# A change to a kernel

A Trainium2 kernel in raw Bass. Each change is traced through the code before it is run; then its result is given, and at the end why.

## The inputs

From the reference program:

~~~python
D_MODEL = 1024
BATCH = 1
SEQ = 512
DEPTH = 2
RMS_EPS = 1e-6
LN_EPS = 1e-5
MIX_WIDTH = D_MODEL
POOL_WIDTH = MIX_WIDTH // 2
POOL_WINDOWS = (2, 4, 8, 16)
POOL_GROUPS = len(POOL_WINDOWS)
POOL_GROUP_DIM = POOL_WIDTH // POOL_GROUPS
SSM_WIDTH = MIX_WIDTH - POOL_WIDTH
SSM_GROUP_DIM = 16
SSM_GROUPS = SSM_WIDTH // SSM_GROUP_DIM
SSM_STATE = 64
DT_MIN = 0.001
DT_MAX = 0.1
CONV_CHANNELS = D_MODEL
CONV_KERNEL = 31
N_EVEN = (DEPTH + 1) // 2
N_ODD = DEPTH // 2
HEAD_DIM = 64
D_FF = 2816
ROPE_THETA = 10000.0
NORM_EPS = 1e-6
NEG_INF = -1e30
A_HEADS = 4
A_VDIM = 2 * HEAD_DIM
A_OUT = A_HEADS * A_VDIM
A_QBLOCK = 128
A_SIZES = (2 * A_HEADS * HEAD_DIM, 2 * A_HEADS * HEAD_DIM, A_OUT)
A_COLS = sum(A_SIZES)
B_HEADS = 8
B_DIM = B_HEADS * HEAD_DIM
B_W_RANK = 64
B_A_RANK = 64
B_G_RANK = 128
B_GN_EPS = 64e-5
B_SIZES = (B_DIM, B_DIM, B_DIM, B_W_RANK, B_A_RANK, B_G_RANK)
B_COLS = sum(B_SIZES)
AB_COLS = A_COLS + B_COLS
C_HEADS = 8
C_KV_GROUPS = 2
CMP_BLOCK = 32
def setup_inputs(seed=0):
    out = dict(first_inputs(seed))
    for name, value in second_inputs(seed + 1).items():
        if name != "x":
            out[name + "_2"] = value
    return out
def setup_inputs(seed=0):
    import zlib
    import numpy as np
    out = dict(_drawn_inputs(seed))
    spreads = {}
    factors = {'ssm_a_re': 64.0,
     'conv_ln_b': 4.896,
     'ffa_norm_2': 4.165,
     'ffb_norm_2': 5.979,
     'diff_subln_2': 21.805,
     'rwkv_a0_2': 3.754,
     'rwkv_kk_2': 5.02,
     'rwkv_ka_2': 2.889,
     'rwkv_lnw_2': 33.538,
     'rwkv_lnb_2': 34.207,
     'nsa_pe_k_2': 64.0,
     'nsa_pe_v_2': 34.576,
     'mlstm_conv_b_2': 64.0,
     'mlstm_ig_b_2': 64.0,
     'mlstm_norm_2': 64.0,
     'final_norm_2': 7.474,
     'ssm_b_re': 2.973,
     'ssm_b_im': 2.998,
     'ssm_c_re': 2.967,
     'ssm_c_im': 2.964,
     'cd_w_in_2': 4.65,
     'cd_w_out_2': 3.624,
     'nsa_w1_k_2': 8.0,
     'nsa_w2_k_2': 8.0,
     'nsa_w1_v_2': 5.131,
     'nsa_w2_v_2': 3.847,
     'mlstm_conv_w_2': 8.0,
     'mlstm_fg_b_2': 8.0}
    for name, (base, spread) in spreads.items():
        noise = np.random.default_rng([zlib.crc32(name.encode()), seed]).standard_normal(out[name].shape)
        drawn = base * np.exp(spread * noise) if base else spread * noise
        out[name] = jnp.asarray(drawn.astype(out[name].dtype))
    for name, factor in factors.items():
        out[name] = (out[name] * factor).astype(out[name].dtype)
    return out
~~~

## The kernel

This version passes the check below. Parts that the changes do not touch are left out, as marked.

~~~python
from contextlib import ExitStack
import math
import numpy as np
import concourse.bass as bass
from concourse import mybir
F32 = mybir.dt.float32
FR = mybir.dt.float32r
I32 = mybir.dt.int32
ACT = mybir.ActivationFunctionType
ALU = mybir.AluOpType
AX = mybir.AxisListType.X
MUL, ADD, SUB, MAX, MIN = ALU.mult, ALU.add, ALU.subtract, ALU.max, ALU.min
P = 128
T = 512
NT = T // P
# ... lines 16 to 34 left out
CONSTS = [
    ("ident", 128), ("ones", 128), ("invpos", 64), ("mask16", 16), ("sign", 1), ("bones", 128), ("rot", 128), ("cos", 512), ("sin", 512),
    ("ccos", 31), ("csin", 31), ("negmask", 128), ("cmpmask", 4 * 32), ("cmprow", 4),
# ... lines 38 to 45 left out
class Count:
    def __init__(self, sem):
        self.sem, self.n, self.value = sem, 0, {}
    def up(self, *names, by=1):
        self.n += by
        for name in names:
            self.value[name] = self.n
        return self.sem, by
# ... lines 54 to 57 left out
    def now(self):
# ... lines 59 to 67 left out
    def wait_ge(self, sem, value):
        if value > self.met.get(sem.name, 0):
            self.met[sem.name] = value
            self.e.wait_ge(sem, value)
class Done:
    def then_inc(self, sem, by):
        return self
class Counting:
    def wait_ge(self, sem, value):
        return None
# ... lines 78 to 83 left out
    def activation(self, out, in_, func, bias=0.0, scale=1.0, accum_out=None):
        return Done()
# ... lines 86 to 109 left out
class Kernel:
    def __init__(self, nc, io, ctx):
# ... lines 112 to 122 left out
        before = (nc.sbuf_base + 31) // 32 * 32
# ... lines 124 to 127 left out
        mem = self.mem = ctx.enter_context(nc.sbuf_tensor("mem", [P, self.total], F32))
# ... lines 129 to 153 left out
        self.weights, self.first = weight_order(io)
# ... lines 155 to 163 left out
        self.P, self.V, self.A, self.G = (self.counts[n] for n in "PVAG")
# ... lines 165 to 178 left out
    def cc(self, name, i=0, n=None):
        n = dict(CONSTS)[name] if n is None else n
        return self.cst[:, CC[name] + i:CC[name] + i + n]
# ... lines 182 to 186 left out
    def take(self, w, name, emptied_by, bank=None):
        if bank is None:
            bank = self.cycle[self.at % len(self.cycle)]
            self.at += 1
        if bank in self.held:
            count, last = self.held[bank]
            w.wait_ge(*count[last])
        self.held[bank] = (emptied_by, name)
        self.bank[name] = bank
        return self.ps[:, bank, :]
# ... lines 197 to 201 left out
    def __init__(self, K, top=0):
        self.K, self.top = K, top
# ... lines 204 to 214 left out
def weight_order(io):
    out, first = [], {}
# ... lines 217 to 223 left out
    first[0] = len(out)
# ... lines 225 to 228 left out
    first[1] = len(out)
# ... lines 230 to 233 left out
    def swiglu(s, n, i):
        first[s] = len(out)
# ... lines 236 to 243 left out
    first[4] = len(out)
# ... lines 245 to 251 left out
    first[7] = len(out)
# ... lines 253 to 256 left out
    nsa = [(io["nsa_w1"][kv, c], 1024, False) for kv in range(2) for c in range(4)]
# ... lines 258 to 264 left out
    return out, first
def b(ap, shape, at):
    return ap.unsqueeze(at).to_broadcast(shape)
# ... lines 268 to 276 left out
def tt(w, out, a, b, op, *names):
    w.wait_ge(*w.own.now)
    w.e.tensor_tensor(out, a, b, op).then_inc(*w.own.up(*names))
def ts(w, out, a, s0, s1, op0, op1, *names):
    w.wait_ge(*w.own.now)
    if op1 is None:
        w.e.tensor_scalar(out, a, s0, None, op0).then_inc(*w.own.up(*names))
    else:
        w.e.tensor_scalar(out, a, s0, s1, op0, op1).then_inc(*w.own.up(*names))
def stt(w, out, a, s, b, op0, op1, *names):
    w.wait_ge(*w.own.now)
    w.e.scalar_tensor_tensor(out=out, in0=a, scalar=s, in1=b, op0=op0, op1=op1).then_inc(*w.own.up(*names))
def recip(w, out, a, *names):
    w.wait_ge(*w.own.now)
    w.e.reciprocal(out, a).then_inc(*w.own.up(*names))
def copy(w, out, a, *names):
    w.wait_ge(*w.own.now)
    w.e.tensor_copy(out, a).then_inc(*w.own.up(*names))
def memset(w, out, value, *names):
    w.wait_ge(*w.own.now)
    w.e.memset(out, value).then_inc(*w.own.up(*names))
def reduce(w, out, a, op, *names):
    w.wait_ge(*w.own.now)
    w.e.tensor_reduce(out, a, AX, op).then_inc(*w.own.up(*names))
def scan(w, out, a, b, init, op0, op1, *names):
    w.wait_ge(*w.own.now)
    w.e.tensor_tensor_scan(out, a, b, init, op0, op1).then_inc(*w.own.up(*names))
def act(w, out, a, func, *names, bias=0.0, scale=1.0, accum_out=None):
    w.wait_ge(*w.own.now)
    if accum_out is None:
        w.e.activation(out, a, func, bias=bias, scale=scale).then_inc(*w.own.up(*names))
    else:
        w.e.activation(out, a, func, bias=bias, scale=scale, accum_out=accum_out).then_inc(*w.own.up(*names))
def weights_hi(K, w, upto):
    K_A = K.A
    while K.made_hi < min(upto, len(K.weights)):
        c = K.made_hi
        n = K.weights[c][1]
        w.wait_ge(*K.counts[f"raw{c % NR}"][c])
        if c >= NH:
            w.wait_ge(*K.P["w", c - NH])
        w.e.activation(K.wts[c % NH].h[:, 0:n], K.raws[c % NR][:, 0:n], ACT.Copy).then_inc(*K_A.up(("w", c)))
        K.made_hi += 1
def weights_lo(K, w, upto):
    while K.made_lo_v < min(upto, len(K.weights)):
        c = K.made_lo_v
        n, gpsimd = K.weights[c][1:]
        if not gpsimd:
            t = K.wts[c % NH].cols(0, n)
            w.wait_ge(*K.A["w", c])
            w.e.tensor_tensor(t.l, K.raws[c % NR][:, 0:n], t.hf, SUB).then_inc(*K.V.up(("w", c)))
        K.made_lo_v += 1
# ... lines 329 to 342 left out
def linear(K, w, name, n_out, kt, xs, ready, emptied_by, banks=None):
    for o in range(n_out):
        acc = K.take(w, (name, o), emptied_by, bank=banks and banks[o])
# ... lines 346 to 355 left out
def linear_tok(K, w, name, n, xs, ready, emptied_by):
    accs = [K.take(w, (name, t), emptied_by) for t in range(NT)]
    for k0 in range(0, 8, 2):
        c, ap = next_weights(K, w)
        for k in (k0, k0 + 1):
            count, event = ready(k)
            w.wait_ge(*count[event])
            for t in range(NT):
                done = mm3(w.e, accs[t][:, 0:n], xs[k].cols(t * P, P), ap.cols((k - k0) * n, n), k == 0, k == 7)
        ends = [(name, t) for t in range(NT)] if k0 == 6 else []
# ... lines 366 to 375 left out
def square_scalar(K, w, s, k, ss, sq, scale=1.0):
    if k > 2:
        w.wait_ge(*K.G["ss", s, k - 2])
    w.e.activation(sq[k % 2] if k else ss, K.x[:, k, :], ACT.Square, scale=scale).then_inc(*K.A.up(("sq", s, k)))
def square_gpsimd(K, w, s, k, ss, sq):
    if k:
        w.wait_ge(*K.A["sq", s, k])
        w.wait_ge(*K.G.now)
        w.e.tensor_tensor(ss, ss, sq[k % 2], ADD).then_inc(*K.G.up(("ss", s, k)))
def gained_scalar(K, w, s, k, gain):
    w.e.activation(K.h[k].h, K.x[:, k, :], ACT.Copy, scale=gain(k)).then_inc(*K.A.up(("h", s, k)))
# ... lines 387 to 391 left out
    acc = K.take(w, ("ms", s), K.V)
    w.wait_ge(*K.G["ss", s, 7])
    mm(w.e, acc, K.cc("ones"), ss, True, True).then_inc(*K.P.up(("ms", s)))
def norm_columns_tensor(K, w, s):
    acc = K.take(w, ("msT", s), K.V)
    for t in range(NT):
        done = mm(w.e, acc[:, t:t + 1], K.ss[:, t * P:(t + 1) * P], K.cc("ones", 0, 1), True, True)
    done.then_inc(*K.P.up(("msT", s)))
def rstd_vector(K, w, name, out, acc, scale, eps):
    w.wait_ge(*K.P[name])
    w.wait_ge(*K.V.now)
    w.e.tensor_scalar(out, acc, scale, eps, MUL, ADD).then_inc(*K.V.up(name))
    w.wait_ge(*K.V.now)
# ... lines 405 to 408 left out
def enter_vector(K, w, s, columns=False):
    weights_lo(K, w, K.first[s] + 3)
# ... lines 411 to 414 left out
def enter_scalar(K, w, s, columns=False):
    weights_hi(K, w, K.first[s] + 3)
# ... lines 417 to 419 left out
def final_tensor(K, w, s):
    acc = K.take(w, ("msT", s), K.V)
    w.wait_ge(*K.G["ss", s, 6])
    for t in range(NT):
        mm(w.e, acc[:, t:t + 1], K.ss[:, t * P:(t + 1) * P], K.cc("ones", 0, 1), t == 0, False)
    w.wait_ge(*K.A["sq", s, 7])
    for t in range(NT):
        done = mm(w.e, acc[:, t:t + 1], K.sq[1][:, t * P:(t + 1) * P], K.cc("ones", 0, 1), False, True)
    done.then_inc(*K.P.up(("msT", s)))
    acc = K.take(w, "final_factor", K.V)
    w.wait_ge(*K.V["final_spread"])
    mm(w.e, acc, K.cc("ones"), K.nb[0], True, True).then_inc(*K.P.up("final_factor"))
def final_vector(K, w, s, gain):
    rstd_vector(K, w, ("msT", s), K.rT, K.acc("msT", s)[:, 0:4], 1.0 / 1024, 1e-6)
    w.wait_ge(*K.A["rstd", ("msT", s)])
    tt(w, K.nb[0].rearrange("p (t n) -> p t n", t=NT), b(K.cc("ident"), [P, NT, P], 1), b(K.rT, [P, NT, P], 2), MUL,
# ... lines 436 to 451 left out
def out_vector(K, w, s, chunks, nxt, gain, factor=None):
# ... lines 453 to 471 left out
def out_gpsimd(K, w, s, chunks, nxt, summed=8):
# ... lines 473 to 522 left out
def even_tensor(K, w):
    E, e = K.even, w.e
# ... lines 525 to 527 left out
    for k in range(8):
        w.wait_ge(*K.A["sq", 0, k])
        for t in range(NT):
# ... lines 531 to 544 left out
        acc = K.take(w, ("InT", n), K.A, bank=3 + n % 3)
# ... lines 546 to 583 left out
    E = K.even
    acc = K.take(w, ("mixed", o), K.V, bank=4 + o)
# ... lines 586 to 589 left out
    E, e = K.even, w.e
# ... lines 591 to 601 left out
    E, e = K.even, w.e
    acc = K.take(w, ("s5", tl), K.A, bank=tl)
# ... lines 604 to 611 left out
def exp_small(w, E, out, in_, *names):
    t0, t1, t2 = E.v[6:9]
    ts(w, t0, in_, 1.0 / math.log(2.0), -126.0, MUL, MAX)
    ts(w, t0, t0, 126.0, 12582912.0, MIN, ADD)
    ts(w, t0, t0, -12582912.0, None, ADD, None)
    stt(w, t1, t0, -0.693359375, in_, MUL, ADD)
    stt(w, t1, t0, 2.12194440e-4, t1, MUL, ADD)
    ts(w, t1, t1, -0.7, 0.7, MAX, MIN)
    ts(w, t2, t1, 1.0 / 5040, None, MUL, None)
    for c in (1.0 / 720, 1.0 / 120, 1.0 / 24, 1.0 / 6, 0.5, 1.0):
        stt(w, t2, t2, c, t1, ADD, MUL)
    ts(w, E.v[12].bitcast(I32), t0, 127.0, 8388608.0, ADD, MUL)
    stt(w, out, t2, 1.0, E.v[12], ADD, MUL, *names)
def even_angles(K, w):
    E = K.even
# ... lines 627 to 631 left out
    ts(w, t0, t3, 1.0 / (2 * math.pi), 12582912.0, MUL, ADD)
    ts(w, t0, t0, -12582912.0, None, ADD, None)
    stt(w, t3, t0, -6.28125, t3, MUL, ADD)
    stt(w, t3, t0, -(2 * math.pi - 6.28125), t3, MUL, ADD)
    ts(w, t3, t3, 3.1415925, -3.1415925, MIN, MAX, "angle")
def even_factors(K, w):
    E = K.even
# ... lines 639 to 643 left out
    ts(w, nr, nr, -1.0, None, ADD, None)
# ... lines 645 to 649 left out
    recip(w, t0, t0)
# ... lines 651 to 659 left out
    E = K.even
# ... lines 661 to 675 left out
def even_inputs(K, w):
    E = K.even
# ... lines 678 to 688 left out
    ts(w, qi, qi, K.cc("sign"), -1.0, MUL, MUL)
    ts(w, pr, pr, K.cc("sign"), None, MUL, None)
    ts(w, pi, pi, -1.0, None, MUL, None)
# ... lines 692 to 703 left out
    E = K.even
# ... lines 705 to 732 left out
    E = K.even
# ... lines 734 to 749 left out
    E = K.even
    w.wait_ge(*K.P["even_u", o])
    acc, factor = positions(K.acc("even_u", o)), positions(K.rstd)
    tt(w, E.us[:, o, :].rearrange("p (j c) -> p j c", j=LC), acc, factor, MUL, ("even_u", o))
def even_z_vector(K, w, o):
    E = K.even
# ... lines 756 to 758 left out
    E = K.even
# ... lines 760 to 778 left out
def even_vector(K, w):
    E = K.even
    c = K.first[0]
# ... lines 782 to 792 left out
    tt(w, E.spread.rearrange("p (t n) -> p t n", t=NT), b(K.cc("ident"), [P, NT, P], 1), b(E.root, [P, NT, P], 2), MUL,
       "even_spread")
    w.wait_ge(*K.A["turn"])
    ts(w, E.turn, E.turn, -1.0, math.pi / 2, MUL, ADD, "quarter")
# ... lines 797 to 865 left out
    E = K.even
# ... lines 867 to 869 left out
    E = K.even
# ... lines 871 to 879 left out
    E = K.even
# ... lines 881 to 888 left out
def even_scalar(K, w):
    E, e = K.even, w.e
    c = K.first[0]
# ... lines 892 to 961 left out
    for o in range(4):
# ... lines 963 to 966 left out
        e.activation(E.gate, K.acc("even_gate", o), ACT.Sigmoid).then_inc(*K.A.up(("even_gate", o)))
# ... lines 968 to 991 left out
    E = K.even
# ... lines 993 to 997 left out
    E, e = K.even, w.e
# ... lines 999 to 1003 left out
def even_gpsimd(K, w):
    E, e = K.even, w.e
    c = K.first[0]
# ... lines 1007 to 1010 left out
    w.wait_ge(*K.G.now)
# ... lines 1012 to 1058 left out
def odd_tensor(K, w):
    E, e = K.odd, w.e
# ... lines 1061 to 1084 left out
    for t in range(NT):
# ... lines 1086 to 1088 left out
    acc = K.take(w, "ln_factor", K.V)
# ... lines 1090 to 1095 left out
    E = K.odd
    acc = K.take(w, ("taps", o), K.V)
# ... lines 1098 to 1108 left out
    E, e = K.odd, w.e
# ... lines 1110 to 1117 left out
def taps_vector(K, w, o, first, last):
    for k in range(first, last):
# ... lines 1120 to 1133 left out
def odd_vector(K, w):
    E, e = K.odd, w.e
    c = K.first[1]
# ... lines 1137 to 1165 left out
    ts(w, E.mean, K.acc("total"), 1.0 / 1024, None, MUL, None, "total")
# ... lines 1167 to 1176 left out
    tt(w, E.spread.rearrange("p (t n) -> p t n", t=NT), b(K.cc("ident"), [P, NT, P], 1), b(E.root, [P, NT, P], 2), MUL,
# ... lines 1178 to 1199 left out
def diags_scalar(K, w, o):
    E = K.odd
    for k in range(on_vector(o), 31):
        before = E.turn(o, k) - NDIAG
# ... lines 1204 to 1206 left out
        w.e.activation(d.h, K.cc("ident"), ACT.Copy, scale=E.taps.hf[:, i:i + 1]).then_inc(*K.A.up())
        w.e.activation(d.l, K.cc("ident"), ACT.Copy, scale=E.taps.lf[:, i:i + 1]).then_inc(*K.A.up(("diags", o)))
def odd_z_scalar(K, w, o):
    E = K.odd
    w.wait_ge(*K.V["odd_z", o])
    w.e.activation(E.z[:, o, :], E.z[:, o, :], ACT.Silu).then_inc(*K.A.up(("odd_z", o)))
def odd_scalar(K, w):
    E, e = K.odd, w.e
    c = K.first[1]
# ... lines 1216 to 1221 left out
    for o in range(8):
# ... lines 1223 to 1225 left out
        e.activation(E.vb[o % 2][:, 1, :], E.vb[o % 2][:, 1, :], ACT.Sigmoid).then_inc(*K.A.up(("odd_gate", o)))
# ... lines 1227 to 1244 left out
    for k in range(9):
        if k < 8:
            w.wait_ge(*K.V["ln", k])
            e.activation(E.c[:, k, :], E.c[:, k, :], ACT.Silu, bias=K.pc("ln_b", k), scale=K.pc("ln_g", k)).then_inc(
# ... lines 1249 to 1256 left out
    for o in range(8):
# ... lines 1258 to 1261 left out
        square_scalar(K, w, 3, o, K.ss, K.sq, scale=K.pc("final_norm", o))
def odd_gpsimd(K, w):
    E = K.odd
# ... lines 1265 to 1284 left out
    up = linear(K, w, ("up", s), FF, 8, K.h, h_ready, K.V)
# ... lines 1286 to 1293 left out
def between_vector(K, w):
    weights_lo(K, w, K.first[3] + 3)
    once, both = K.hidden.rstd1, K.rstd
    w.wait_ge(*K.P["ms", 2])
    ts(w, once, K.acc("ms", 2), 1.0 / 1024, 1e-6, MUL, ADD, ("ms", 2))
    ts(w, both, once, 1e-6, None, MUL, None)
    stt(w, both, K.acc("ms", 3), 1.0 / 1024, both, MUL, ADD, ("ms", 3))
    recip(w, both, both, ("inverse", ("ms", 3)))
    recip(w, once, once, ("inverse", ("ms", 2)))
    w.wait_ge(*K.A["rstd", ("ms", 3)])
def swiglu_vector(K, w, s, nxt, gain):
    c = K.first[s]
# ... lines 1306 to 1324 left out
def swiglu_scalar(K, w, s, nxt, gain):
    c = K.first[s]
# ... lines 1327 to 1338 left out
def swiglu_gpsimd(K, w, s, nxt):
# ... lines 1340 to 1346 left out
    out_gpsimd(K, w, s, lambda o: K.first[s] + 2 * FF + 3 * o + 2, nxt, 7 if nxt == 9 else 8)
NC = 16
def rope_tensor(K, w, name, o, raw, n):
    acc = K.take(w, (name, "turned", o), K.V)
# ... lines 1351 to 1374 left out
class Ab:
    def __init__(self, K):
        m = Area(K)
        self.AR = m.flat(4 * 1024).rearrange("p (a t c s) -> p a t c s", a=4, t=NT, c=2)
        at = K.area + m.top
        self.BK = m.flat(4 * 1024).rearrange("p (a t c s) -> p a t c s", a=4, t=NT, c=2)
# ... lines 1381 to 1393 left out
        self.vt = m.tiles(4)
# ... lines 1395 to 1406 left out
        sets = [self.vt[:, i, :] for i in range(4)] + [spare[:, 0:T], spare[:, T:2 * T]]
# ... lines 1408 to 1420 left out
        vt = K.mem[:, at + 8 * T:at + 12 * T]
        self.units = [AbSet(high[:, 1024 * i:1024 * i + 1024], vt[:, 256 * i:256 * i + 256],
                            spare[:, 256 * i:256 * i + 256], vt[:, 1024 + 256 * i:1280 + 256 * i],
                            K.nb[0][:, P * (3 - i):P * (4 - i)]) for i in range(4)]
        self.states = [high[:, 256 * i:256 * i + 256].rearrange("p (a v) -> p a v", a=4) for i in range(2)]
        self.sqb = vt.rearrange("p (k n) -> p k n", k=4)
# ... lines 1427 to 1463 left out
def v4(a):
    return a.rearrange("p (t s) -> p t s", t=NT)
def ab_low_tensor(K, w, a):
    E, cols = K.ab, slice(a * P, (a + 1) * P)
# ... lines 1468 to 1470 left out
        acc = K.take(w, (name, a), K.A)
        mm(w.e, acc, E.w2[r, cols], E.wa[r, :], True, True).then_inc(*K.P.up((name, a)))
def ab_heads_tensor(K, w, name, source, ready):
    acc = K.take(w, ("ms", name), K.V)
# ... lines 1475 to 1479 left out
    acc = K.take(w, (name, a), K.V)
# ... lines 1481 to 1483 left out
    acc = K.take(w, ("bonus", a), K.V)
    w.wait_ge(*K.V["rk", a])
    mm(w.e, v4(acc), K.cc("bones"), K.ab.be(a), True, True).then_inc(*K.P.up(("bonus", a)))
def ab_lower_tensor(K, w, a):
    E = K.ab
    w.wait_ge(*K.V["prepared", a])
    accs = [K.take(w, ("L", a, par), K.V, bank=6 + par) for par in range(2)]
    for t in range(NT):
# ... lines 1492 to 1495 left out
def ab_attention_tensor(K, w):
    E, e = K.ab, w.e
    w.wait_ge(*K.V["k", "rope", 3])
    for i in range(20):
# ... lines 1500 to 1517 left out
        if 3 <= i < 19:
# ... lines 1519 to 1524 left out
            for kt in range(t + 1):
                done = mm(e, ob[:, t * P:(t + 1) * P], E.vt[:, kt, hd * P:(hd + 1) * P],
# ... lines 1527 to 1538 left out
def ab_tensor(K, w):
    E, e = K.ab, w.e
# ... lines 1541 to 1560 left out
    for first, name in ((0, "q"), (4, "k")):
        for o, _ in enumerate(linear(K, w, name, 4, 8, K.h, h_ready, K.A)):
            n = first + o
# ... lines 1564 to 1599 left out
        acc = K.take(w, ("mean", a), K.V)
# ... lines 1601 to 1610 left out
        acc = K.take(w, ("gate", a), K.V)
# ... lines 1612 to 1619 left out
        acc = K.take(w, ("solved", i), K.A, bank=3)
# ... lines 1621 to 1628 left out
    E, e = K.ab, w.e
    a, t, z = i // 4, i % 4, E.units[i % 4]
    acc = K.take(w, ("turn", i), K.A, bank=0)
# ... lines 1632 to 1676 left out
    E = K.ab
# ... lines 1678 to 1688 left out
    E = K.ab
# ... lines 1690 to 1698 left out
def ab_lower_vector(K, w, a):
    E = K.ab
    w.wait_ge(*K.P["L", a])
    both = K.ps[:, 6:8, 0:128].rearrange("p r (t s) -> p r t s", t=NT)
# ... lines 1703 to 1705 left out
    E = K.ab
# ... lines 1707 to 1732 left out
    E = K.ab
# ... lines 1734 to 1745 left out
def ab_attention_vector(K, w):
    E = K.ab
    for i in range(17):
        if i < 16:
# ... lines 1750 to 1755 left out
            w.wait_ge(*K.V.now)
            w.e.tensor_reduce(st[:, 0:2], both[:, :, 0:n], AX, MAX, negate=True).then_inc(*K.V.up(("max", i)))
        if i:
# ... lines 1759 to 1762 left out
            recip(w, st[:, 4:6], st[:, 2:4])
# ... lines 1764 to 1767 left out
def ab_project_vector(K, w, n):
    E = K.ab
    if n < 14:
        weights_lo(K, w, K.first[4] + n + 3)
# ... lines 1772 to 1781 left out
def ab_vector(K, w):
    E = K.ab
    c = K.first[4]
    enter_vector(K, w, 4, columns=True)
    ts(w, E.mu1, K.pc("mu", 0, 14), -1.0, 1.0, MUL, ADD)
    ts(w, E.ka1, K.pc("ka", 0, 4), -1.0, 1.0, MUL, ADD)
    ts(w, E.sub, K.pc("subln"), 1.0 - LAM0, None, MUL, None, "columns")
    lam = E.lam
    for n in range(14):
# ... lines 1791 to 1797 left out
        if n == 7:
            w.wait_ge(*K.A["lam"])
            tt(w, lam[:, 4:5], lam[:, 3:4], lam[:, 2:3], SUB)
            ts(w, lam[:, 5:6], lam[:, 4:5], -LAM0, None, ADD, None)
# ... lines 1802 to 1812 left out
    for o in range(8):
# ... lines 1814 to 1829 left out
        if o == 4:
            tt(w, E.cos, K.cc("cos"), K.rstd, MUL)
            tt(w, E.sin, K.cc("sin"), K.rstd, MUL)
            w.wait_ge(*K.V.now)
# ... lines 1834 to 1841 left out
    for i in range(19):
# ... lines 1843 to 1852 left out
        if i == 2:
            w.wait_ge(*K.P["ms", "subln"])
            ts(w, E.rs[0:4, :], K.acc("ms", "subln")[0:4, :], 1.0 / 128, 1e-6, MUL, ADD, ("ms", "subln"))
        if 4 <= i < 8:
            part = E.rs[0:4, P * (i - 4):P * (i - 3)]
            recip(w, part, part, ("inverse", ("ms", "subln")))
# ... lines 1859 to 1900 left out
def ab_out_a_vector(K, w, o):
    weights_lo(K, w, K.first[4] + 26 + o + 4)
# ... lines 1903 to 1905 left out
    E = K.ab
# ... lines 1907 to 1909 left out
    E = K.ab
# ... lines 1911 to 1914 left out
    E = K.ab
# ... lines 1916 to 1921 left out
    E, z, u = K.ab, K.ab.units[i % 4], 8 * (i // 4) + i % 4
# ... lines 1923 to 1931 left out
    E = K.ab
# ... lines 1933 to 1938 left out
def ab_attention_scalar(K, w):
    E, e = K.ab, w.e
    for i in range(20):
# ... lines 1942 to 1948 left out
        if i < 16:
# ... lines 1950 to 1953 left out
            for c in range(2):
                e.activation(E.pr[(2 * i + c) % 6][:, 0:n], E.scores(K, i)[:, c, 0:n], ACT.Exp, bias=st[:, c:c + 1],
                             accum_out=st[:, 2 + c:3 + c]).then_inc(*K.A.up(("score", i, c)))
        if 1 <= i < 17:
# ... lines 1958 to 1960 left out
            e.activation(E.dg[(i - 1) % 3], K.cc("ident"), ACT.Copy, scale=E.st[(i - 1) % 4][:, 4:5]).then_inc(
# ... lines 1962 to 1969 left out
def ab_rates_scalar(K, w, a):
    E = K.ab
# ... lines 1972 to 1974 left out
    w.e.activation(E.sets[a % 2][0], K.acc("decay", a), ACT.Sigmoid, bias=K.pc("w0", a)).then_inc(
        *K.A.up(("decay", a)))
    w.wait_ge(*K.P["rate", a])
    w.e.activation(E.aa[:, a, :], K.acc("rate", a), ACT.Sigmoid, bias=K.pc("a0", a)).then_inc(*K.A.up(("rate", a)))
    w.wait_ge(*K.P["ms", "kk"])
    w.wait_ge(*K.A.now)
    w.e.activation(E.be(a), v4(E.aa[:, a, :]), ACT.Identity, bias=E.ka1[:, a:a + 1], scale=K.pc("ka", a)).then_inc(
        *K.A.up(("rates", a)))
def ab_decays_scalar(K, w, a):
    E, e = K.ab, w.e
    sg, s2, s3 = E.sets[a % 2]
    w.wait_ge(*K.V["sums", a])
    e.activation(s3, s3, ACT.Exp, scale=-DECAY).then_inc(*K.A.up())
    e.activation(sg, s2, ACT.Exp, scale=DECAY).then_inc(*K.A.up())
    w.wait_ge(*K.A.now)
    e.activation(s2, s2, ACT.Exp, scale=-DECAY).then_inc(*K.A.up(("decays", a)))
    w.wait_ge(*K.A.now)
# ... lines 1992 to 2000 left out
def ab_scalar(K, w):
    E, e = K.ab, w.e
    c = K.first[4]
    enter_scalar(K, w, 4, columns=True)
# ... lines 2005 to 2007 left out
    for n in range(14):
# ... lines 2009 to 2011 left out
        e.activation(E.shifted(j), v4(E.raw[n % 2][:, 1:T + 1]), ACT.Copy, scale=E.mu1[:, j:j + 1]).then_inc(
            *K.A.up(("own", n)))
        if 2 <= n < 6:
            a = n - 2
            w.wait_ge(*K.V["mixed_in", a])
            e.activation(E.al(a), E.ka(a), ACT.Copy, scale=K.pc("kk", a)).then_inc(*K.A.up())
            w.wait_ge(*K.A.now)
            e.activation(E.be(a), E.al(a), ACT.Square).then_inc(*K.A.up(("kk2", a)))
        if n == 4:
            w.wait_ge(*K.V["lam"])
            e.activation(E.lam[:, 2:4], E.lam[:, 0:2], ACT.Exp).then_inc(*K.A.up("lam"))
        if n == 6:
# ... lines 2024 to 2026 left out
            e.activation(E.gl, E.gl, ACT.Sigmoid).then_inc(*K.A.up("gl"))
# ... lines 2028 to 2048 left out
    for t in range(4):
        w.wait_ge(*K.P["av", t])
        e.activation(E.vt[:, t, :], K.acc("av", t), ACT.Copy, scale=K.rT[:, t:t + 1]).then_inc(*K.A.up(("av", t)))
# ... lines 2052 to 2078 left out
def rwkv_scalar(K, w, i):
    E, e = K.ab, w.e
# ... lines 2081 to 2084 left out
    if 1 <= i < 18:
        w.wait_ge(*K.P["solved", i])
        acc = K.acc("solved", i)
        if i >= 2:
            e.activation(E.units[(i - 2) % 4].uw, acc[:, 0:256], ACT.Copy, scale=-1.0).then_inc(
# ... lines 2090 to 2102 left out
    E = K.ab
# ... lines 2104 to 2109 left out
def ab_gpsimd(K, w):
    E, e = K.ab, w.e
# ... lines 2112 to 2148 left out
    out_gpsimd(K, w, 4, lambda o: K.first[4] + 34 + o, 5)
STEPS = [(hd, br, t) for hd in range(4) for br in range(2) for t in (3, 0, 2, 1)]
class Cd:
    def __init__(self, K):
# ... lines 2153 to 2167 left out
        self.kv, self.vk = (self.q[:, 2 + k, :] for k in range(2)), (self.kk[:, k, :] for k in range(2))
        self.kv, self.vk = list(self.kv), list(self.vk)
        self.vt = m.flat(NT * 280).rearrange("p (t c) -> p t c", t=NT)
# ... lines 2171 to 2184 left out
        self.gt = m.flat(NT * 24).rearrange("p (t c) -> p t c", t=NT)
# ... lines 2186 to 2195 left out
    def gates(self, t, hd, br):
        return self.gt.rearrange("p t (g c) -> p t g c", g=2)[:, t, :, 3 * hd + br]
# ... lines 2198 to 2203 left out
def cd_tensor(K, w):
    E, e = K.cd, w.e
# ... lines 2206 to 2215 left out
                *K.P.up("F0"))
    for o in linear(K, w, "og", 4, 8, K.h, h_ready, K.V):
        if o == 1:
            acc = K.take(w, "cT", K.V)
            w.wait_ge(*K.V["C0"])
            for t in range(NT):
                done = tr(K, e, acc[:, 4 * t:4 * t + 4], E.C0[:, t * P:(t + 1) * P])
            done.then_inc(*K.P.up("cT"))
    linear_tok(K, w, "dv", T, K.h, h_ready, K.A)
    for _ in linear(K, w, "blocks", 2, 8, K.h, h_ready, K.V):
        pass
    cq = linear(K, w, "cq", 4, 8, K.h, h_ready, K.A)
    ck = linear(K, w, "ck", 2, 8, K.h, h_ready, K.A)
    for i in range(8):
        if i < 4:
            next(cq)
        elif i < 6:
            next(ck)
        elif i == 6:
            linear_tok(K, w, "cv", 280, K.h, h_ready, K.A)
        if i == 4:
            compress_turn_tensor(K, w, 0)
        compress_tensor(K, w, i // 4, i % 4)
    mlstm_tensor(K, w)
    nsa_tensor(K, w)
    K.ring(0, 1, 2, 3, 4, 5, 6, 7)
    out_tensor(K, w, 7, E.y2, 8, lambda k: (K.V, ("cd_y2", k)))
def compress_tensor(K, w, kv, n):
    E = K.cd
    acc = K.take(w, ("cx", kv), K.A, bank=6 + kv) if n == 0 else K.acc("cx", kv)
    c, ap = next_weights(K, w)
    w.wait_ge(*K.V["CX", kv])
    for j in range(4):
        x = E.CX[kv].cols(64 * (4 * n + j), 64)
        done = mm3(w.e, acc[0:64, 0:256], x, ap.cols(j * 256, 256), n == 0 and j == 0, n == 3 and j == 3)
# ... lines 2251 to 2257 stand in the diff
    done.then_inc(*K.P.up(("cxT", kv)))
def compressed_tensor(K, w, part):
    E, e = K.cd, w.e
    if part == 0:
        w.wait_ge(*K.landed("nsa_w2"))
        w.wait_ge(*K.A["gelu", 3])
        acc = K.take(w, "vcm", K.A, bank=6)
        for g in range(2):
            for o in range(2):
                done = mm(e, acc[32 * g:32 * g + 31, 64 * g:64 * g + 64], E.hidn[:, 2 + o, 31 * g:31 * g + 31],
                          E.w2[:, 2 + o, :], o == 0, o == 1)
        done.then_inc(*K.P.up("vcm"))
    elif part == 1:
        acc = K.take(w, ("kcm", 0), K.A, bank=6)
        for g in range(2):
            for o in range(2):
                done = mm(e, acc[64 * g:64 * g + 64, 0:31], E.w2[:, o, :], E.hidn[:, o, 31 * g:31 * g + 31], o == 0,
                          o == 1)
        done.then_inc(*K.P.up(("kcm", 0)))
    else:
        K.ring(6)
# ... lines 2279 to 2285 stand in the diff
            both = pair_of(K, j)
            for c in range(2):
                r = slice(64 * c, 64 * c + 64)
# ... lines 2289 to 2294 stand in the diff
            if u == 0:
                ad = K.take(w, "ad", K.A, bank=7)
            w.wait_ge(*K.V["e1", u])
            for c in range(2):
                hd = 2 * p + c
                e1 = E.es[u % 3][:, c, s * P:T]
                an = K.take(w, ("an", hd), K.V, bank=4 + hd % 3) if s == 0 else K.acc("an", hd)
                mm(e, an[:, s * P:T], E.dv[:, s, hd * P:(hd + 1) * P], e1, s == 0, s == 3)
# ... lines 2303 to 2310 stand in the diff
        w.wait_ge(*K.A["sq", hd])
        done = mm(w.e, acc[0:4, :], K.cc("quarters", 4 * hd, 4), K.cd.sq[hd], hd == 0, hd == 3)
    done.then_inc(*K.P.up("n2"))
def nsa_tensor(K, w):
    E, e = K.cd, w.e
    for i in range(35):
        if i == 1:
            mlstm_sums_tensor(K, w)
        if i < 32:
            hd, br, t = STEPS[i]
            both = pair_of(K, turn_of(i))
            n = (t + 1) * P
            for g in range(2):
                r = slice(64 * g, 64 * g + 64)
                K.take(w, ("nscore", i, g), K.A, bank=2 * (turn_of(i) % 2) + g)
                done = mm(e, both[:, g, 0:n], E.q[r, hd, t * P:n], E.kk[r, br, 0:n], True, True)
            done.then_inc(*K.P.up(("nscore", i)))
        for q in range(4):
            if i == first_of(q):
                acc = K.take(w, ("cscore", q), K.V, bank=7 - q % 2)
                w.wait_ge(*K.V["kcd"])
                for t in range(NT):
                    done = mm(e, acc[:, 64 * t:64 * t + 64], E.q[:, q, t * P:(t + 1) * P], E.kcd, True, True)
                done.then_inc(*K.P.up(("cscore", q)))
            if i == first_of(q) + 3:
                acc = K.take(w, ("cpt", q), K.A, bank=7 - q % 2)
                w.wait_ge(*K.V["cpr", q])
                for t in range(NT):
                    done = tr(K, e, acc[0:64, t * P:(t + 1) * P],
                              E.pc[q % 2][:, 2 * t:2 * t + 2, :].rearrange("p u n -> p (u n)"))
                done.then_inc(*K.P.up(("cpt", q)))
        if 2 <= i < 34:
            u = i - 2
            hd, br, t = STEPS[u]
            for g in range(2):
                acc = K.take(w, ("npt", u, g), K.A, bank=4 + g)
# ... lines 2347 to 2350 left out
        if i >= 3:
# ... lines 2352 to 2359 left out
            for kt in range(t + 1):
                for g in range(2):
                    at = 128 * br + 64 * g
                    done = mm(e, ob[64 * g:64 * g + 64, t * P:(t + 1) * P], E.vt[:, kt, at:at + 64],
                              E.pt[u % 2][:, g, kt * P:(kt + 1) * P], u % 8 == 0 and kt == 0, br == 1 and kt == t)
            done.then_inc(*K.P.up(("npv", u), *([("oc", hd)] if u % 8 == 7 else [])))
def cd_vector(K, w):
    E = K.cd
    c = K.first[7]
    enter_vector(K, w, 7, columns=True)
# ... lines 2370 to 2373 left out
    ts(w, gr[0:36, :], gr[0:36, :], K.pc("gate_b")[0:36, :], None, ADD, None, "gates_d")
# ... lines 2375 to 2377 left out
    for o in range(4):
# ... lines 2379 to 2386 left out
        ts(w, s1, r[:, 0:T], K.pc("mconv_w", 4 * o), K.pc("mconv_b", o), MUL, ADD)
        for k in range(1, 4):
            stt(w, s1, r[:, k:k + T], K.pc("mconv_w", 4 * o + k), s1, MUL, ADD, ("conved", o))
        if o == 0:
            w.wait_ge(*K.A["softplus"])
            ts(w, E.lf, gr[32:36, :], 0.0, None, MIN, None)
# ... lines 2393 to 2395 left out
            w.wait_ge(*K.P["F0"])
            copy(w, F0, K.acc("F0")[0:4, :], "F0")
            tt(w, C0, gr[0:4, :], F0, SUB, "C0")
            scan(w, G0, one[0:4, :].to_broadcast([4, T]), C0, 0.0, MUL, MAX)
    tt(w, F0, F0, G0, ADD)
    ts(w, F0, F0, -1.0, 85.0, MUL, MIN)
    ts(w, F0, F0, -85.0, None, MAX, None)
    ts(w, G0, G0, -1.0, None, MUL, None, "G0")
    for o in range(4):
        weights_lo(K, w, c + 5 + o + 3)
        w.wait_ge(*K.P["og", o])
        tt(w, E.og[:, o, :], K.acc("og", o), K.rstd, MUL, ("og", o))
        if o == 2:
            w.wait_ge(*K.P["cT"])
            copy(w, E.cT, K.acc("cT")[:, 0:16], "cT")
    for t in range(4):
        weights_lo(K, w, c + 9 + t + 3)
    w.wait_ge(*K.A["qk", 3])
    for o in range(2):
        ts(w, E.qk[:, o, :], E.qk[:, o, :], 0.125, None, MUL, None)
    stt(w, E.cos, K.cc("cos"), 0.125, K.rstd, MUL, MUL)
    stt(w, E.sin, K.cc("sin"), 0.125, K.rstd, MUL, MUL)
    for o in range(2):
        weights_lo(K, w, c + 13 + o + 3)
        w.wait_ge(*K.P["blocks", o])
        w.e.tensor_tensor(E.kv[o], K.acc("blocks", o), K.rstd, MUL).then_inc(*K.V.up(("blocks", o)))
    for o in range(6):
        weights_lo(K, w, c + 15 + 2 * o + 3)
        if o < 2:
            z = (E.KCX, E.VCX)[o]
            w.wait_ge(*K.A["CX", o])
            tt(w, E.CX[o].l, z.rearrange("p j n -> p (j n)"), E.CX[o].hf, SUB, ("CX", o))
        if o == 5:
            compress_vector(K, w, 0)
            cd_keys_vector(K, w)
        if o:
# ... lines 2432 to 2442 stand in the diff
    out_vector(K, w, 7, lambda o: c + 33 + o, 8, lambda k: K.pc("ffb_norm", 8 + k))
def cd_keys_vector(K, w):
    E = K.cd
    ts(w, E.cos, E.cos, 8.0, None, MUL, None)
    ts(w, E.sin, E.sin, 8.0, None, MUL, None)
    w.wait_ge(*K.V.now)
def cd_rope_vector(K, w, o):
    E = K.cd
    name, dst = ("cq", E.q[:, o, :]) if o < 4 else ("ck", E.kk[:, o - 4, :])
    turned_vector(K, w, name, o % 4, dst, *E.rope[o % 2], o % 2, E.cos, E.sin)
def compress_vector(K, w, kv):
    E = K.cd
    w.wait_ge(*K.P["cxT", kv])
    copy(w, E.pb[:, 2 * kv:2 * kv + 2], K.acc("cxT", kv)[:, 62:127:64], ("pb", 2 * kv), ("pb", 2 * kv + 1))
def mlstm_vector(K, w):
    E = K.cd
    for j in range(9):
        if j < 8:
            p, s = j // 4, j % 4
            if j > 2:
                w.wait_ge(*K.P["e1", j - 3])
# ... lines 2464 to 2469 stand in the diff
            mlstm_head_vector(K, w, 0)
        if j:
            s = (j - 1) % 4
            e1 = E.es[(j - 1) % 3][:, :, s * P:T]
            w.wait_ge(*K.A["e1", j - 1])
# ... lines 2475 to 2481 stand in the diff
                r = slice(64 * g, 64 * g + 64)
# ... lines 2483 to 2488 stand in the diff
    E = K.cd
    w.wait_ge(*K.A["sq", hd])
    stt(w, E.og[:, hd, :], K.acc("an", hd), K.pc("mnorm", hd), E.og[:, hd, :], MUL, MUL, ("an", hd))
def mlstm_rows_vector(K, w, part):
    E = K.cd
    a = E.gr[0:4, :]
    if part == 0:
        w.wait_ge(*K.A["bound"])
        w.wait_ge(*K.A["ad"])
        tt(w, a, a, E.F0, MAX)
        ts(w, a, a, 1e18, 1e-15, MIN, MAX, "greater")
    elif part == 1:
        w.wait_ge(*K.A["greater2"])
        w.wait_ge(*K.P["n2"])
        stt(w, a, K.acc("n2")[0:4, :], 1.0 / 128, a, MUL, ADD, "n2")
    else:
        w.wait_ge(*K.A["root"])
        half = a[:, 256 * (part - 2):256 * (part - 1)]
        w.e.reciprocal(half, half).then_inc(*K.V.up("factors"))
def mlstm_out_vector(K, w, p, part):
    E = K.cd
    if part == 0:
        w.wait_ge(*K.landed("factor_spread"))
        og = E.og[:, 2 * p:2 * p + 2, :]
        tt(w, og, og, E.qk[:, 2 * p:2 * p + 2, :], MUL, ("F", 2 * p), ("F", 2 * p + 1))
    else:
        for hd in (2 * p, 2 * p + 1):
            w.wait_ge(*K.A["cd_y2", hd])
            tt(w, E.y2[hd].l, E.og[:, hd, :], E.y2[hd].hf, SUB, ("cd_y2", hd))
def nsa_vector(K, w):
    E = K.cd
    for i in range(33):
        if i < 32:
            hd, br, t = STEPS[i]
            n = (t + 1) * P
            both, st = pair_of(K, turn_of(i)), E.st[i % 4]
# ... lines 2525 to 2527 left out
            w.wait_ge(*K.V.now)
# ... lines 2529 to 2554 left out
def compressed_scores_vector(K, w, q):
    E = K.cd
    s4 = K.acc("cscore", q)[:, 0:256].rearrange("p (t g n) -> p t g n", t=NT, g=2)
# ... lines 2558 to 2560 left out
    tt(w, s4, s4, b(K.cc("cmpmask").rearrange("p (t n) -> p t n", t=NT), [P, NT, 2, 32], 2), ADD)
    w.wait_ge(*K.V.now)
    w.e.tensor_reduce(low, s3, AX, MAX, negate=True).then_inc(*K.V.up())
    tt(w, E.pc[q % 2], s3, b(low, [P, 8, 32], 2), ADD, ("cscore", q))
def compressed_probs_vector(K, w, q):
    E = K.cd
# ... lines 2567 to 2569 left out
    recip(w, f, sums)
    f2 = f.rearrange("p (t g) -> p t g", g=2)
    tt(w, f2, f2, E.gates(slice(0, NT), q, 0), MUL)
    tt(w, pc, pc, b(f, [P, 8, 32], 2), MUL, ("cpr", q))
def cd_scalar(K, w):
    E, e = K.cd, w.e
    c = K.first[7]
# ... lines 2577 to 2579 left out
    enter_scalar(K, w, 7, columns=True)
    weights_hi(K, w, c + 4)
    g1 = E.gr[32:36, :]
    w.wait_ge(*K.V["gates_d"])
    act(w, E.sp, g1, ACT.Abs)
    act(w, E.sp, E.sp, ACT.Exp, scale=-1.0)
    act(w, E.sp, E.sp, ACT.Ln, "softplus", bias=1.0)
    for o in range(4):
        weights_hi(K, w, c + 1 + o + 3)
        w.wait_ge(*K.V["conved", o])
        e.activation(E.qk[:, o, :], E.s1, ACT.Silu).then_inc(*K.A.up(("qk", o)))
    for o in range(4):
        weights_hi(K, w, c + 5 + o + 3)
        w.wait_ge(*K.V["og", o])
        e.activation(E.og[:, o, :], E.og[:, o, :], ACT.Sigmoid).then_inc(*K.A.up(("og", o)))
    for t in range(4):
        weights_hi(K, w, c + 9 + t + 3)
    for t in range(4):
        w.wait_ge(*K.P["dv", t])
        e.activation(E.dv[:, t, :], K.acc("dv", t), ACT.Copy, scale=K.rT[:, t:t + 1]).then_inc(*K.A.up(("dv", t)))
    for o in range(2):
        weights_hi(K, w, c + 13 + o + 3)
    for o in range(6):
        weights_hi(K, w, c + 15 + 2 * o + 3)
        if o < 2:
            z = (E.KCX, E.VCX)[o]
            w.wait_ge(*K.G["blocks", o])
            e.activation(E.CX[o].h, z.rearrange("p j n -> p (j n)"), ACT.Copy).then_inc(*K.A.up(("CX", o)))
        if o == 4:
            compress_rows_scalar(K, w, 0)
        if o == 5:
            compress_scalar(K, w, 0)
        name = "cq" if o < 4 else "ck"
        if o > 1:
            w.wait_ge(*K.V["cq" if o < 6 else "ck", "rope", o - 2])
        rope_scalar(K, w, name, o % 4, E.rope[o % 2][0], T)
        weights_hi(K, w, c + 15 + 2 * o + 4)
    for t in range(4):
        weights_hi(K, w, c + 27 + t + 3)
# ... lines 2619 to 2627 stand in the diff
    nsa_scalar(K, w)
    out_scalar(K, w, 7, lambda o: c + 33 + o, 8, lambda k: K.pc("ffb_norm", 8 + k))
def compress_rows_scalar(K, w, kv):
    w.wait_ge(*K.P["cx", kv])
    w.e.activation(K.cd.hidr[0:64, kv, :], K.acc("cx", kv)[0:64, 0:256], ACT.Copy).then_inc(*K.A.up(("cx", kv)))
def compress_scalar(K, w, kv):
    E = K.cd
    for o in range(2):
        i = 2 * kv + o
        w.wait_ge(*K.V["pb", i])
        w.e.activation(E.hidn[:, i, :], K.acc("cxT", kv)[:, 64 * o:64 * o + 62], ACT.Gelu_apprx_tanh,
# ... lines 2639 to 2645 stand in the diff
        if j > 2:
            w.wait_ge(*K.P["e1", j - 3])
        if j < 3:
            w.wait_ge(*K.landed("gate_spread"))
        for c in range(2):
            hd = 2 * p + c
            e1 = E.es[j % 3][:, c, :]
            if s < 3:
                e.activation(e1[:, s * P + P:T], E.gm[hd][:, s * P + P:T], ACT.Exp,
                             bias=E.cT[:, 4 * s + hd:4 * s + hd + 1]).then_inc(*K.A.up())
        for c in range(2):
            diagonal = E.es[j % 3][:, c, s * P:s * P + P]
            w.wait_ge(*K.V["diagonal", j, c])
# ... lines 2659 to 2674 stand in the diff
def mlstm_squares_scalar(K, w, p):
    E = K.cd
    for hd in (2 * p, 2 * p + 1):
        w.wait_ge(*K.P["an", hd])
        w.e.activation(E.sq[hd], K.acc("an", hd), ACT.Square).then_inc(*K.A.up(("sq", hd)))
def mlstm_out_scalar(K, w, p):
    E = K.cd
    for hd in (2 * p, 2 * p + 1):
        w.wait_ge(*K.V["F", hd])
        w.e.activation(E.y2[hd].h, E.og[:, hd, :], ACT.Copy).then_inc(*K.A.up(("cd_y2", hd)))
def nsa_scalar(K, w):
    E, e = K.cd, w.e
    a = E.gr[0:4, :]
    for i in range(34):
        if i >= 2:
            u = i - 2
            n = (STEPS[u][2] + 1) * P
            w.wait_ge(*K.P["npt", u])
            if u > 1:
                w.wait_ge(*K.P["npv", u - 2])
            e.activation(E.pt[u % 2][:, :, 0:n], K.ps[:, 4:6, 0:n], ACT.Copy).then_inc(
                *K.A.up(("npt", u, 0), ("npt", u, 1)))
        if i < 32:
            hd, br, t = STEPS[i]
            n, st = (t + 1) * P, E.st[i % 4]
            if i > 2:
                w.wait_ge(*K.P["npt", i - 3])
            w.wait_ge(*K.V["nmax", i])
            for g in range(2):
                e.activation(E.pr[i % 3][:, g, 0:n], pair_of(K, turn_of(i))[:, g, 0:n], ACT.Exp, bias=st[:, g:g + 1],
                             accum_out=st[:, 2 + g:3 + g]).then_inc(*K.A.up(("nscore", i, g)))
        if i == 2:
            w.wait_ge(*K.V["greater"])
            e.activation(a, a, ACT.Square, scale=1e-3).then_inc(*K.A.up("greater2"))
        for q in range(4):
            if i == first_of(q):
                pc = E.pc[q % 2]
                w.wait_ge(*K.V["cscore", q])
                e.activation(pc, pc, ACT.Exp).then_inc(*K.A.up(("cexp", q)))
# ... lines 2714 to 2732 left out
def cd_gpsimd(K, w):
    E = K.cd
# ... lines 2735 to 2758 left out
    out_gpsimd(K, w, 7, lambda o: K.first[7] + 33 + o, 8)
def blocks_gpsimd(K, w, o):
    E, e = K.cd, w.e
# ... lines 2762 to 2764 left out
    for half in range(2):
        e.dma_start(E.vk[o][64 * half:64 * half + 64, :], E.kv[o][64 - 64 * half:128 - 64 * half, :]).then_inc(
            *landed.up("landed", by=16))
    for other in range(2):
        if other:
            w.wait_ge(*landed["landed"])
        src = (E.kv, E.vk)[other][o].rearrange("p (n s) -> p s n", s=16)
# ... lines 2772 to 2844 left out
        K = Kernel(nc, io, ctx)
# ... lines 2846 to 2854 left out
def _constants():
# ... lines 2856 to 2884 left out
    put("cmprow", (t.T >= 31))
# ... lines 2886 to 3002 left out
~~~

## The check

Each version is built for the chip and then run in the instruction-level simulator with its race detector on. The run must end, and the outputs must be finite and agree with the reference within bounds. A version can fail by a data race, a semaphore race, a deadlock, NaN or inf, wrong values, a read of memory that it has not written, or a refusal by the build. The simulator fills memory that was never written with NaN and refuses most reads of bytes that still belong to an earlier tile.

## Change 1, to the kernel above

~~~diff
--- before.py
+++ after.py
@@ -2251,7 +2251,7 @@
     done.then_inc(*K.P.up(("w", c), *([("cx", kv)] if n == 3 else [])))
 def compress_turn_tensor(K, w, kv):
     E = K.cd
-    acc = K.take(w, ("cxT", kv), K.A, bank=6 + kv)
+    acc = K.take(w, ("cxT", kv), K.A, bank=6)
     for o in range(2):
         done = mm(w.e, acc[:, 64 * o:64 * o + 64], E.hidr[0:64, kv, o * P:(o + 1) * P], K.cc("ident", 0, 64)[0:64, :],
                   True, True)
@@ -2279,7 +2279,6 @@
         rope_tensor(K, w, "kcm", 0, E.rope[0][0], 31)
 def mlstm_tensor(K, w):
     E, e = K.cd, w.e
-    compress_turn_tensor(K, w, 1)
     for j in range(10):
         if j < 8:
             p, s = j // 4, j % 4
@@ -2289,6 +2288,8 @@
                 K.take(w, ("ms_score", j, c), K.V, bank=2 * (j % 2) + c)
                 done = mm(e, both[:, c, s * P:T], E.qk[r, 2 + p, s * P:s * P + P], E.qk[r, p, s * P:T], True, True)
             done.then_inc(*K.P.up(("ms_score", j)))
+        if j == 1:
+            compress_turn_tensor(K, w, 1)
         if j >= 2:
             u = j - 2
             p, s = u // 4, u % 4
@@ -2303,8 +2304,8 @@
                 done = mm(e, ad[0:4, s * P:T], K.cc("quarters", 4 * hd, 4), e1, u == 0 and c == 0, hd == 3 and s == 3)
             done.then_inc(*K.P.up(("e1", u), *([("an", 2 * p), ("an", 2 * p + 1)] if s == 3 else []),
                                   *(["ad"] if u == 7 else [])))
-        if 1 <= j < 4:
-            compressed_tensor(K, w, j - 1)
+        if 3 <= j < 6:
+            compressed_tensor(K, w, j - 3)
 def mlstm_sums_tensor(K, w):
     acc = K.take(w, "n2", K.V, bank=7)
     for hd in range(4):
@@ -2432,11 +2433,6 @@
             cd_rope_vector(K, w, o - 1)
         weights_lo(K, w, c + 15 + 2 * o + 4)
     cd_rope_vector(K, w, 5)
-    weights_lo(K, w, c + 35)
-    w.wait_ge(*K.A["gates_c"])
-    seen = E.gt.rearrange("p t (h r) -> p t h r", r=3)[:, :, :, 0]
-    tt(w, seen, seen, b(K.cc("cmprow"), [P, NT, 8], 2), MUL)
-    compress_vector(K, w, 1)
     mlstm_vector(K, w)
     weights_lo(K, w, c + 37)
     nsa_vector(K, w)
@@ -2464,6 +2460,7 @@
             for c in range(2):
                 hd = 2 * p + c
                 w.wait_ge(*K.landed("gate_spread"))
+                w.wait_ge(*K.P["cv", 3])
                 stt(w, E.es[j % 3][:, c, s * P:s * P + P], E.gm[hd][:, s * P:s * P + P],
                     E.cT[:, 4 * s + hd:4 * s + hd + 1], K.cc("causal"), ADD, ADD, ("diagonal", j, c))
         if j == 6:
@@ -2475,7 +2472,15 @@
             w.wait_ge(*K.P["ms_score", j - 1])
             tt(w, e1, e1, pair_of(K, j - 1)[:, :, s * P:T], MUL, ("e1", j - 1), ("ms_score", j - 1, 0),
                ("ms_score", j - 1, 1))
-        if j == 3:
+        if j == 1:
+            compress_vector(K, w, 1)
+        if j == 2:
+            w.wait_ge(*K.A["gates_c"])
+            ts(w, E.gt, E.gt, 1.0, 3e38, ADD, MIN)
+            recip(w, E.gt, E.gt)
+            seen = E.gt.rearrange("p t (h r) -> p t h r", r=3)[:, :, :, 0]
+            tt(w, seen, seen, b(K.cc("cmprow"), [P, NT, 8], 2), MUL)
+        if j == 5:
             rope_vector(K, w, "kcm", 0, E.kcm, E.rope[0], 31, K.cc("ccos"), K.cc("csin"))
             w.wait_ge(*K.G["vcm_zeros"])
             for g in range(2):
@@ -2483,6 +2488,8 @@
                 copy(w, E.kcd[r, 32 * g:32 * g + 31], E.kcm[r, :], "kcd")
         if j == 6:
             mlstm_head_vector(K, w, 1)
+        if j == 6 or j == 7:
+            weights_lo(K, w, K.first[7] + 28 + j)
     mlstm_head_vector(K, w, 2)
     mlstm_head_vector(K, w, 3)
 def mlstm_head_vector(K, w, hd):
@@ -2619,9 +2626,6 @@
     for t in range(4):
         w.wait_ge(*K.P["cv", t])
         e.activation(E.vt[:, t, :], K.acc("cv", t)[:, 0:280], ACT.Copy, scale=K.rT[:, t:t + 1]).then_inc(*K.A.up(("cv", t)))
-    w.wait_ge(*K.A.now)
-    e.activation(E.gt, E.vt[:, :, 256:280], ACT.Sigmoid).then_inc(*K.A.up("gates_c"))
-    weights_hi(K, w, c + 35)
     compress_rows_scalar(K, w, 1)
     mlstm_scalar(K, w)
     weights_hi(K, w, c + 37)
@@ -2639,7 +2643,7 @@
                        bias=E.pb[:, i:i + 1]).then_inc(*K.A.up(("gelu", i), ("cxT", kv)))
 def mlstm_scalar(K, w):
     E, e = K.cd, w.e
-    compress_scalar(K, w, 1)
+    c5 = K.first[7] + 34
     w.wait_ge(*K.V["cT"])
     for j in range(8):
         p, s = j // 4, j % 4
@@ -2659,16 +2663,22 @@
             e.activation(diagonal, diagonal, ACT.Exp).then_inc(*K.A.up(("e1", j)))
         if j == 0:
             e.activation(E.F0, E.F0, ACT.Exp).then_inc(*K.A.up("bound"))
-        if j == 1:
+            w.wait_ge(*K.A["cv", 3])
+            e.activation(E.gt, E.vt[:, :, 256:280], ACT.Exp, scale=-1.0).then_inc(*K.A.up("gates_c"))
+        if j == 2:
+            compress_scalar(K, w, 1)
+        if j == 3:
             w.wait_ge(*K.P["vcm"])
             w.wait_ge(*K.G["vcm_zeros"])
             for g in range(2):
                 r, n = slice(32 * g, 32 * g + 31), slice(64 * g, 64 * g + 64)
                 e.activation(E.vcm[r, n], K.acc("vcm")[r, n], ACT.Copy).then_inc(*K.A.up("vcm"))
-        if j == 2:
+        if j == 4:
             rope_scalar(K, w, "kcm", 0, E.rope[0][0], 31)
         if j == 5:
             mlstm_squares_scalar(K, w, 0)
+        if j == 5 or j == 6:
+            weights_hi(K, w, c5 + j - 5)
     mlstm_squares_scalar(K, w, 1)
     w.wait_ge(*K.P["ad"])
     e.activation(E.gr[0:4, :], K.acc("ad")[0:4, :], ACT.Abs).then_inc(*K.A.up("ad"))
~~~

### Trace

1. The diff in order.
- `compress_turn_tensor`: for kv=1 the bank of `("cxT", kv)` goes from 7 to 6.
- `mlstm_tensor`: the kv=1 turn moves from before the loop to j==1, after the `ms_score` matmuls. `compressed_tensor` parts 0..2 move from j=1..3 to j=3..5.
- `cd_vector`: `weights_lo(c + 35)`, the `gates_c` wait with the `seen` multiply, and `compress_vector(K, w, 1)` leave.
- `mlstm_vector`: a wait on `K.P["cv", 3]` before each diagonal. `compress_vector` at j==1, gate arithmetic at j==2, kcm rope at j==5, weights at j==6 and 7.
- `cd_scalar`: the Sigmoid into `E.gt` and `weights_hi(c + 35)` leave.
- `mlstm_scalar`: Exp into `E.gt` at j==0, `compress_scalar(1)` at j==2, the vcm copy at 3, rope at 4, weights at 5 and 6.

2. Bank of the turn. `take` does `if bank in self.held: ... w.wait_ge(*count[last])`, so the chosen bank decides the event waited for. For kv=0, bank 6 was last taken by `("cx", 0)`, emptied by `K.A`, so the take waits for `K.A["cx", 0]`. For kv=1 in the old code, bank 7 was last taken by `("cx", 1)`, and the take waited for `K.A["cx", 1]`. In the new code, bank 6 was last taken by `("cxT", 0)`, so the take waits for `K.A["cxT", 0]`, which `compress_scalar(K, w, 0)` gives at o==5. As PSUM reuse this is sound: the gelus have read bank 6 before it is overwritten, and the vector copy of `pb` precedes those gelus.

3. What else did that wait carry? The turn's operand is `E.hidr[0:64, kv, o * P:(o + 1) * P]`. Its writer is `compress_rows_scalar`: `w.e.activation(K.cd.hidr[0:64, kv, :], K.acc("cx", kv)[0:64, 0:256], ...)` with `K.A.up(("cx", kv))`. The body of `compress_turn_tensor` is fully printed across listing and diff: E, the take, the loop of two matmuls, `then_inc`. It has no wait of its own on `K.A["cx", kv]`. The question is whether an earlier wait on the tensor queue covers this for kv=1.

4. Scalar order near it: `("cv", 0..3)` copies, then `compress_rows_scalar(K, w, 1)`, then `mlstm_scalar`. Thus `A["cx", 1]` has a count above `A["cv", 3]`. It waits for `P["cx", 1]`, posted by the tensor engine's last compress matmul at i=7.

5. Tensor order after `P["cx", 1]`. `mlstm_tensor` starts.
- j=0: takes of banks 0 and 1, then two score matmuls.
- j=1: takes of banks 2 and 3, two more, then the turn.

The mlstm takes can wait only on events already recorded as holders: those banks' earlier tenants, from the linear, cv and rope work. The scalar events among them are at most `A["cv", 3]`, below `A["cx", 1]`, and the only holder named `("cx", 1)` sits in bank 7. `cd_rope_vector(K, w, 5)` has no printed dependence on `A["cx", 1]`. The first wait in this loop that depends on the scalar mlstm part comes at j=2, one trip after the turn. No `next_weights` is called between i=7 and the turn. Bank 7 is next taken by `"ad"` at j=2, and this does wait for `A["cx", 1]`, too late.

6. So the tensor read of `hidr[0:64, 1, :]` and the ScalarE write of it hang on one shared predecessor, `P["cx", 1]`, with no edge between them. The four score matmuls in between take time and could let the Activation copy end first, yet that is duration, not order. The Trainium skill's architecture page says that engines run in parallel and synchronize only through semaphores. The other way round is unordered as well: if the copy is late, the matmul takes unwritten bytes. A detector of missing order reports the pair even on a lucky schedule.

7. Correction check for step 5: could the wait for `A["cxT", 0]` be later than cx 1? `compress_scalar(K, w, 0)` stands at o==5, before the cv copies, hence before `compress_rows_scalar(K, w, 1)`. Its value is smaller. The edge stays missing.

8. Deadlock by the moves.
- Vector j=1 does diagonals 1, e1 0, then waits for `P["cxT", 1]`, from tensor j=1, which needs nothing of vector j=1.
- Scalar j=2 waits for `V["pb", 2]`, given by vector j=1.
- Tensor j=3 part 0 waits for `A["gelu", 3]`, scalar j=2; its score take needs vector j=2, whose `gates_c` comes from scalar j=0.
- Scalar j=3 waits for `P["vcm"]`, tensor j=3.
- Scalar j=4 rope needs kcm from tensor j=4; tensor j=5 turns it; vector j=5 consumes it.

No cycle appears.

9. Bank 6 afterwards: cxT 1, vcm at j=3 (waits `A["cxT", 1]`), kcm at j=4 (waits `A["vcm"]`), turned at j=5, then `("an", 2)` at u=4, j=6, bank 4 + 2 = 6, which waits on the turned release by vector j=5. Heads 0 and 1 use 4 and 5; head 3 uses 4. Each handover has a take, so no collision on bank 6.

10. Gates: Exp(-x), then add 1, capped at 3e38, then reciprocal gives a sigmoid. `E.gt` is written by ScalarE with `gates_c`, and the vector waits for it before the in-place work. `tt` and `recip` wait on own counts. The Exp read of `vt` waits for `A["cv", 3]`. This closes.

11. Weights: the vector reaches first + 34 and + 35 at j=6 and 7, the scalar the same at j=5 and 6. No tensor weight is needed in that loop, so the delay is harmless.

12. Weighing. The one fault found is the lost hidr edge: moving to bank 6 removed the sole wait for `A["cx", 1]` ahead of the turn. It is missing on every schedule, and values may still come out right in simulated time, which makes a report of unordered accesses the likeliest first failure; an unwritten read is second. The forecast is a data race on `hidr`.

Verdict before the run: it fails with a data race (chance of passing: 6 in 100).

### Result

The version deadlocked.

~~~text
DeadlockException: Deadlock detected!
simulate(): machine quiescent with 52 timeline(s) still parked — deadlock:
  core 0 I-11395: parked on SemWait { wait: SyncWait { sync_type: semaphore, id: 101, ant_name: Some("vector_out"), wait_mode: sem_ge_imm, wait_value: Some(1551), wait_reg: None }, receive_overhead_ns: 29 }
  core 0 I-
~~~

## Trying a fix

The message names one waiter, I-11395, parked on `vector_out` at 1551; it is cut before any engine is named. In `cd_vector` the last `weights_lo` call before `mlstm_vector` now reaches `c + 15 + 2 * 5 + 4`, so `c + 29`, exclusive. The diff removed `weights_lo(c + 35)`. The TensorE still needs chunks up to `c + 32` for "cv" and the last compress steps. The next Vector call comes at j == 6, but Vector j=0 already waits for `P["cv", 3]`. TensorE likely waits for the low half of `c + 29`, and each waits for the other. Vector must supply low halves through `c + 32` before that loop; ScalarE already makes those high halves. The hidr edge of steps 3 to 6 is also missing and needs its wait.

~~~diff
--- before.py
+++ after.py
@@ -2253,4 +2253,5 @@
     E = K.cd
     acc = K.take(w, ("cxT", kv), K.A, bank=6)
+    w.wait_ge(*K.A["cx", kv])
     for o in range(2):
         done = mm(w.e, acc[:, 64 * o:64 * o + 64], E.hidr[0:64, kv, o * P:(o + 1) * P], K.cc("ident", 0, 64)[0:64, :],
@@ -2434,4 +2435,5 @@
         weights_lo(K, w, c + 15 + 2 * o + 4)
     cd_rope_vector(K, w, 5)
+    weights_lo(K, w, c + 33)
     mlstm_vector(K, w)
     weights_lo(K, w, c + 37)
~~~

Bound `c + 33` matches the ScalarE loop that runs before its "cv" waits, so the Vector call cannot wait for later work, and TensorE gets all chunks it uses before `mlstm_tensor`. The wait on `A["cx", kv]` orders hidr and adds no cycle, since `compress_rows_scalar` precedes `mlstm_scalar`. The risks are a left-out DMA queue that wants chunk `c + 33` or `c + 34` consumed before `gate_spread`, or overlapping areas now guarded only by `P["cv", 3]`. Success is likelier than either. Chance of passing: 77 in 100.

The patched version passed the check.

The run confirms that the patched version, not run on a chip, ends and passes; neither hunk was tested alone. `weights_lo(K, w, c + 33)` cures the deadlock. Naming chunk `c + 29` guessed at left-out "cv" flags. Four chunks return ahead of `mlstm_vector`; `c + 33` and `c + 34` stay delayed. For kv=0 the new `("cx", kv)` wait repeats the take's; it could stand before `compress_turn_tensor(K, w, 1)` instead.

## Why change 1 failed

The deciding rule is from the code: an in-order queue must not wait for work that needs its own later increment. Before the change, `weights_lo(K, w, c + 35)` ahead of `mlstm_vector` kept it. The printed `False` of the nsa chunks makes the low parts of c+31 and c+32 VectorE's, so the cycle closes through `P["ms_score", 0]` whatever the "cv" flags are. A chip would hang too; no run shows it.

The trace in hindsight. Step 11 ends in a false conclusion: "No tensor weight is needed in that loop, so the delay is harmless". The first half holds, but the chunks before that loop were still owed. It checked the new targets 34 and 35, not where the vector stood before them. Step 8 wrote "No cycle appears" after ordering only the mlstm events, and left out vector j=0's wait on `K.P["cv", 3]`, and did not ask which chunks TensorE must consume before it posts that event or `P["ms_score", 0]`, which vector j=1 awaits. Step 12 built on both, so its count of one fault and its forecast of a data race as the first failure were wrong.

The `hidr` finding in steps 3 to 7 is a separate fault: on the printed lines, nothing orders the turn after `A["cx", 1]`. The deadlock came first, and no run had the weights mended without the new wait, so no race report was seen. The patched version closes it with `w.wait_ge(*K.A["cx", kv])`.

To carry over. When a change removes or delays a call that prepares shared weight chunks on one queue, count the chunks made before that queue's next waits, and compare with the chunks that the awaited engine must consume to satisfy them.
